# A change to a kernel

A Trainium2 kernel in raw Bass. Each change is traced through the code before it is run; then its result is given, and at the end why.

## The inputs

From the reference program:

~~~python
D_MODEL = 1024
BATCH = 1
SEQ = 1024
DEPTH = 1
CHUNK = 64
HEAD_DIM = 64
N_HEADS_A = 8
N_KV_A = 2
GROUP_A = N_HEADS_A // N_KV_A
N_HEADS_B = 8
WIDTH_A = N_HEADS_A * HEAD_DIM
KV_WIDTH_A = N_KV_A * HEAD_DIM
WIDTH_B = N_HEADS_B * HEAD_DIM
MIX_WIDTH = WIDTH_A + WIDTH_B
WINDOW = 128
WIN_CHUNKS = WINDOW // CHUNK
BAND = WIN_CHUNKS * CHUNK
NUM_BUCKETS = 32
MAX_DISTANCE = 128
Q_BLOCK = 128
EPS = 1e-6
NEG_INF = -1e30
IN_SIZES = (WIDTH_A, KV_WIDTH_A, KV_WIDTH_A, WIDTH_A, WIDTH_B, WIDTH_B, WIDTH_B, WIDTH_B, N_HEADS_B)
IN_WIDTH = sum(IN_SIZES)
SPLITS = tuple(int(v) for v in np.cumsum(IN_SIZES)[:-1])
kernel_name = "hymba_swa_sinks_fox_gated_hybrid"
_drawn_inputs = setup_inputs
def setup_inputs(seed: int = 0) -> dict:
    key = jax.random.key(seed)
    ks = jax.random.split(key, 12)
    f32 = jnp.float32
    x = jax.random.normal(ks[0], (BATCH, SEQ, D_MODEL), f32)
    norm_gain = 1.0 + 0.05 * jax.random.normal(ks[1], (DEPTH, D_MODEL), f32)
    w_in = jax.random.normal(ks[2], (DEPTH, D_MODEL, IN_WIDTH), f32) * D_MODEL ** -0.5
    b_forget = 1.0 + 0.1 * jax.random.normal(ks[3], (DEPTH, N_HEADS_B), f32)
    q_norm_a = 1.0 + 0.05 * jax.random.normal(ks[4], (DEPTH, HEAD_DIM), f32)
    k_norm_a = 1.0 + 0.05 * jax.random.normal(ks[5], (DEPTH, HEAD_DIM), f32)
    q_norm_b = 1.0 + 0.05 * jax.random.normal(ks[6], (DEPTH, HEAD_DIM), f32)
    k_norm_b = 1.0 + 0.05 * jax.random.normal(ks[7], (DEPTH, HEAD_DIM), f32)
    sinks = 0.5 * jax.random.normal(ks[8], (DEPTH, N_HEADS_A), f32)
    rel_bias_table = 0.5 * jax.random.normal(ks[9], (NUM_BUCKETS, N_HEADS_A), f32)
    w_out = jax.random.normal(ks[10], (DEPTH, MIX_WIDTH, D_MODEL), f32) * MIX_WIDTH ** -0.5
    return {"x": x, "norm_gain": norm_gain, "w_in": w_in, "b_forget": b_forget,
            "q_norm_a": q_norm_a, "k_norm_a": k_norm_a, "q_norm_b": q_norm_b, "k_norm_b": k_norm_b,
            "sinks": sinks, "rel_bias_table": rel_bias_table, "w_out": w_out}
def setup_inputs(seed=0):
    import zlib
    import numpy as np
    out = dict(_drawn_inputs(seed))
    spreads = {}
    factors = {'b_forget': 4.281,
     'q_norm_a': 8.0,
     'k_norm_a': 8.0,
     'q_norm_b': 6.853,
     'k_norm_b': 7.403,
     'sinks': 8.0,
     'rel_bias_table': 2.797}
    for name, (base, spread) in spreads.items():
        noise = np.random.default_rng([zlib.crc32(name.encode()), seed]).standard_normal(out[name].shape)
        drawn = base * np.exp(spread * noise) if base else spread * noise
        out[name] = __import__('jax').numpy.asarray(drawn.astype(out[name].dtype))
    for name, factor in factors.items():
        out[name] = (out[name] * factor).astype(out[name].dtype)
    return out
~~~

## The kernel

This version passes the check below. Parts that the changes do not touch are left out, as marked.

~~~python
from contextlib import ExitStack
import numpy as np
import concourse.bass as bass
from concourse import mybir
F32 = mybir.dt.float32
F32R = mybir.dt.float32r
BF16 = mybir.dt.bfloat16
ALU = mybir.AluOpType
ACT = mybir.ActivationFunctionType
AX = mybir.AxisListType
P = 128
SEQ = 1024
DM = 1024
HD = 64
NH = 8
WID = NH * HD
NT = SEQ // P
NK = DM // P
NP = NH // 2
PAIR = 2 * HD
CHUNK = 64
KEYS_A = 192
BUCKETS = 32
# ... lines 24 to 26 left out
KV = 2 * 2 * HD
QA, KA, GA, QB, KB, VB, GB, FB = 0, 512, 768, 1280, 1792, 2304, 2816, 3328
# ... lines 29 to 34 stand in the diff
    with ExitStack() as ctx:
        at = [16512]
        def place(name, shape, dt, offset=None):
            size = int(np.prod(shape[1:])) * (2 if dt == BF16 else 4)
            o = at[0] if offset is None else offset
            if offset is None:
                at[0] += (size + 31) // 32 * 32
            return nc.alloc_sbuf_tensor_at(name, shape, dt, offset=o)
# ... lines 43 to 46 left out
        def sem(name):
            return ctx.enter_context(nc.semaphore(name))
        r_hhi, r_hlo = region(32768), region(32768)
        r_w = region(32768)
        r_raw = region(16384)
        r_qk = region(3 * 16384)
        r_vb = region(16384)
        r_ka = region(8192)
        r_vabias = region(4096 + 6176)
        r_work = region(12288)
# ... lines 57 to 60 left out
        w_raw = place("w_raw", [P, NK, 512], F32, r_raw)
        qkT = place("qkT", [P, 3, NP, SEQ], F32, r_qk)
        v_b = place("v_b", [P, NT, WID], F32, r_vb)
        kTa = place("kTa", [P, 2, SEQ], F32, r_ka)
        v_a = place("v_a", [P, NT, PAIR], F32, r_vabias)
        bias_a = place("bias_a", [P, NH, KEYS_A + 1], F32, r_vabias + 4096)
# ... lines 67 to 69 left out
        toep = place("toep", [P, NH, KEYS_A], F32, r_qk + 32768 + 8192)
        toep_row = place("toep_row", [NH, TOEP], F32, r_qk + 32768 + 8192 + 6144)
        fz = place("fz", [NH, SEQ], F32, r_qk + 16384)
        fe = place("fe", [NH, SEQ], F32, r_qk + 16384 + 4096)
        f_ones = place("f_ones", [NH, SEQ], F32, r_qk + 16384 + 8192)
        c_row = place("c_row", [NH, SEQ], F32, r_qk + 16384 + 12288)
        sq = place("sq", [P, 2, 512], F32, r_work)
# ... lines 77 to 87 stand in the diff
        k_hi0 = place("k_hi0", [P, 2, 512], F32R, r_raw + 4096)
        k_lo0 = place("k_lo0", [P, 2, 512], F32R, r_vabias + 4096)
# ... lines 90 to 95 left out
        c_keys = place("c_keys", [P, 2, SEQ], F32, r_raw + 8192)
        prob_big = place("prob_big", [P, 2, SEQ], F32, r_work)
        prob_small = place("prob_small", [P, 2, SEQ // 2], F32, r_work + 8192)
# ... lines 99 to 102 left out
        yT_hi = place("yT_hi", [P, 2, NK, P], F32R, r_vb)
        yT_lo = place("yT_lo", [P, 2, NK, P], F32R, r_vb + 8192)
# ... lines 105 to 107 left out
        flip = place("flip", [P, P], F32, r_vb + 2048)
        ident_h = place("ident_h", [P, P], BF16)
        mask_h = place("mask_h", [P, P], BF16)
        hot = place("hot", [BUCKETS, TOEP], F32, r_vb)
        bf = place("bf", [P, NH], F32, r_vb + 3072)
        table = place("table", [BUCKETS, NH], F32, r_vb + 3584)
# ... lines 114 to 120 left out
        sink = columns(NH)
        eps_t = columns(1)
        x_ss, x_rt, x_rs = columns(NT), columns(NT), columns(NT)
        ss, rt, rs = (columns(2 * NH).rearrange("p (t h) -> p t h", t=2) for _ in range(3))
# ... lines 125 to 130 stand in the diff
        def scores_b(u):
            b = 0 if u % 2 == 0 else 2 + (u // 2) % 2
            return ps[:, b:b + 2 - u % 2, :].rearrange("p b s -> p (b s)")
        def slot_b(u):
            return 8 * ((u // 8) % 2) + TILE_B[u % 8]
        def is_last(p):
            return isinstance(p, int) and p == NP
        s_x = [sem(f"x_in{i}") for i in range(4)]
        s_gain = sem("gain_in")
        s_w = [sem("w_half0_in"), sem("w_half1_in")]
        s_small, s_bf = sem("small_in"), sem("forget_bias_in")
        s_hot = sem("hot_in")
        s_toepw, s_toepr, s_cw = sem("toep_out"), sem("toep_in"), sem("c_out")
        s_ck, s_wo = sem("c_keys_in"), sem("wo_in")
        s_xr = [sem("x_res_in0"), sem("x_res_in1")]
        s_o = [sem("out_stored0"), sem("out_stored1")]
        s_cst, s_zero = sem("constants_set"), sem("consts_base")
        s_xsq, s_xrt, s_xrs, s_xn = sem("x_squared"), sem("x_root"), sem("x_rstd"), sem("x_normed")
        s_xT, s_hhi, s_hlo = sem("x_turned"), sem("hT_hi_set"), sem("hT_lo_set")
        s_whi, s_wlo, s_wused = sem("w_hi_set"), sem("w_lo_set"), sem("w_slice_used")
        s_proj, s_evac = sem("projected"), sem("projection_read")
        s_sq, s_ss, s_rt, s_rs = sem("squared"), sem("squares_summed"), sem("root_set"), sem("rstd_set")
        s_T, s_Te = sem("qk_turned"), sem("qk_stored")
        s_gsc = sem("gains_scaled")
        s_f, s_fT, s_fa, s_fd = sem("f_tok_set"), sem("f_turned"), sem("f_act"), sem("f_dve")
# ... lines 156 to 162 stand in the diff
        s_PT0, s_PT1 = sem("probs_turned0"), sem("probs_turned1")
        s_pa, s_pd = sem("probs_T_by_act"), sem("probs_T_by_dve")
        s_O, s_y = sem("pv_made"), sem("y_written")
        s_ee, s_dt, s_rd = sem("sink_exp"), sem("denominator_set"), sem("denominator_inverted")
        s_yo, s_ga = sem("y_unscaled"), sem("y_a_gated")
        s_wohi, s_wolo = sem("wo_hi_set"), sem("wo_lo_set")
        s_yT, s_yhi, s_ylo = sem("y_turned"), sem("yT_hi_set"), sem("yT_lo_set")
        s_op, s_osb = sem("out_made"), sem("out_added")
# ... lines 171 to 176 left out
        def _(sp):
# ... lines 178 to 181 left out
            def load_w(n, half):
                if n >= 1:
                    sp.wait_ge(s_wlo, NK * (n - 1) + 4 * half + 4)
                c = chunk_cols(n)
                sp.dma_start(w_raw[:, 4 * half:4 * half + 4, :],
                             w_in[512 * half:512 * half + 512, c:c + 512].rearrange("(k p) c -> p k c", p=P)
                             ).then_inc(s_w[half], 16)
            load_x(0)
            sp.dma_start(gain_row[:, :], norm_gain.partition_broadcast(P)).then_inc(s_gain, 16)
            for half in range(2):
                rows = w_in[512 * half:512 * half + 512, :]
                sp.dma_start(w_raw[:, 4 * half:4 * half + 4, 0:KV],
                             rows[:, KA:KA + KV].rearrange("(k p) c -> p k c", p=P)).then_inc(s_w[half], 16)
                sp.dma_start(w_raw[:, 4 * half:4 * half + 4, KV:KV + NH],
                             rows[:, FB:FB + NH].rearrange("(k p) c -> p k c", p=P)).then_inc(s_w[half], 16)
# ... lines 197 to 200 left out
            for i, gain in enumerate((q_norm_a, q_norm_b, k_norm_b, k_norm_a)):
                twice = bass.AP(tensor=gain.tensor, offset=0, ap=[[0, 2], [1, HD], [1, 1]])
                sp.dma_start(g_raw[:, i:i + 1], twice).then_inc(s_small, 16)
            sp.dma_start(sink[:, :], sinks.partition_broadcast(P)).then_inc(s_small, 16)
# ... lines 205 to 208 left out
            load_w(1, 0)
            load_w(1, 1)
# ... lines 211 to 213 left out
            spread = bass.AP(tensor=toep_dram.tensor, offset=0, ap=[[1, P], [TOEP, NH], [1, KEYS_A]])
            sp.dma_start(toep[:, :, :], spread).then_inc(s_toepr, 16)
            sp.wait_ge(s_fd, 4)
# ... lines 217 to 228 stand in the diff
                        src = qkT[head_rows(r), which, bass.ds(p, 1), :].rearrange("p a (c s) -> p (a c) s", c=2)
                        sp.dma_start(dst[head_rows(half), :, :], src).then_inc(s_st[r], 16)
                sp.dma_start(c_keys[:, r:r + 1, :], c_dram[bass.ds(p * 2 + r, 1), :].partition_broadcast(P)
                             ).then_inc(s_st[r], 16)
            def load_wo(k):
                sp.dma_start(wo_raw[:, :], w_out[bass.ds(k * P, P), :]).then_inc(s_wo, 16)
# ... lines 235 to 253 stand in the diff
            stage_b(0, 0)
            load_wo(0)
# ... lines 256 to 258 left out
            with sp.Fori(1, NP) as p:
                sp.wait_ge(s_L, p * 16 + 57)
# ... lines 261 to 263 left out
                sp.wait_ge(s_L, p * 16 + 65)
# ... lines 265 to 267 left out
            sp.wait_ge(s_wolo, NK - 1)
            load_wo(NK - 1)
# ... lines 270 to 276 stand in the diff
                if t >= 1:
                    sp.wait_ge(s_osb, 2 * (t - 1) + 2)
                    sp.dma_start(out[(t - 1) * P:t * P, :], o_sb[:, (t - 1) % 2, :]).then_inc(s_o[(t - 1) % 2], 16)
            for b in range(2):
                c = slice(512 * b, 512 * b + 512)
# ... lines 282 to 286 left out
        def _(pool):
# ... lines 288 to 294 left out
                                    base=-(P - 1), pattern=[[1, P]], channel_multiplier=1).then_inc(s_cst, 1)
            nc.gpsimd.affine_select(out=mask_h[:, :], in_=mask_h[:, :], compare_op=ALU.is_ge, fill=BIG,
# ... lines 297 to 306 stand in the diff
                    pool.wait_ge(semaphore, q)
                    pool.reg_add(q, q, step)
# ... lines 309 to 315 stand in the diff
                nc.gpsimd.tensor_tensor(low, q_raw[HD:P, :, :], f32(low), ALU.subtract).then_inc(s_qlo, 1)
                wait_next(s_qlo, q_los, 1, r + 1 if known else None)
            def split_wo(k):
                hi, lo = (w[:, bass.ds(k, 1), :].rearrange("p a c -> p (a c)") for w in (wo_hi, wo_lo))
                wait_next(s_wo, parts, 16, 16 * (k + 1) if isinstance(k, int) else None)
# ... lines 321 to 327 left out
            with pool.Fori(1, NP) as p:
# ... lines 329 to 334 left out
        def _(act):
            def split_hi(n, cols, ks):
                for k in ks:
# ... lines 338 to 345 left out
                    nc.scalar.copy(w_hi[:, k, 0:cols], w_raw[:, k, 0:cols]).then_inc(s_whi, 1)
            def square_x(t):
# ... lines 348 to 353 left out
                nc.scalar.activation(x_rt[:, t:t + 1], x_ss[:, t:t + 1], ACT.Sqrt, scale=1.0 / DM,
                                     bias=eps_t[:, 0:1]).then_inc(s_xrt, 1)
# ... lines 356 to 360 left out
            def norm_roots(j, t, groups):
                act.wait_ge(s_proj, j + 1)
                if not (isinstance(j, int) and j < 2):
                    act.wait_ge(s_ss, j - 1)
                nc.scalar.activation(sq[:, t % 2, 0:groups * HD], ps[:, t % BANKS, 0:groups * HD],
                                     ACT.Square).then_inc(s_sq, 1)
                act.wait_ge(s_ss, j + 1)
                nc.scalar.activation(rt[:, t % 2, 0:groups], ss[:, t % 2, 0:groups], ACT.Sqrt, scale=1.0 / HD,
                                     bias=eps_t[:, 0:1]).then_inc(s_rt, 1)
            def store_ka(j):
                act.wait_ge(s_T, j + 1)
                nc.scalar.activation(kTa[:, :, j * P:(j + 1) * P],
                                     ps[:, 4 + j % 2, 0:2 * P].rearrange("p (g c) -> p g c", g=2),
                                     ACT.Copy, scale=g_sc[:, 3:4]).then_inc(s_Te, 1)
            def store_qk(which, j, t):
                act.wait_ge(s_T, j + 1)
                nc.scalar.activation(qkT[:, bass.ds(which, 1), :, t * P:(t + 1) * P].rearrange("p a b c -> p (a b) c"),
                                     ps[:, 4 + t % 2, :].rearrange("p (g c) -> p g c", g=NP),
                                     ACT.Copy, scale=g_sc[:, bass.ds(which, 1)]).then_inc(s_Te, 1)
# ... lines 380 to 399 left out
            for t in range(NT):
# ... lines 401 to 405 left out
                if t < LAG:
                    store_ka(NT - LAG + t)
                else:
                    store_qk(0, NT + t - LAG, t - LAG)
                if t == 3:
                    act.wait_ge(s_fd, 2)
                    nc.scalar.activation(fe[:, :], fe[:, :], ACT.Exp).then_inc(s_fa, 1)
                    act.wait_ge(s_fa, 1)
                    nc.scalar.activation(fe[:, :], fe[:, :], ACT.Ln, bias=1.0).then_inc(s_fa, 1)
            act.wait_ge(s_cw, 16)
            with act.Fori(2, 4) as n:
                for t in range(NT):
# ... lines 418 to 423 left out
                    if t < LAG:
                        store_qk(n - 2, j - LAG, NT - LAG + t)
                    else:
                        store_qk(n - 1, j - LAG, t - LAG)
            def exp_scores(p, u, base, pr, slot):
# ... lines 429 to 462 stand in the diff
                if t == NT - 1:
                    split_hi(6, 512, [NK - 1])
                act.wait_ge(s_proj, 5 * NT + t + 1)
                if t >= 2:
                    act.wait_ge(s_evac, 5 * NT + t - 1)
# ... lines 468 to 470 left out
                    split_high(0, 0, 1)
                if t == NT - 2:
# ... lines 473 to 487 stand in the diff
            with act.Fori(1, NP) as p:
                attend_b(p, range(-8, 8))
# ... lines 490 to 492 left out
            for t in range(NT):
                for b in range(2):
# ... lines 495 to 497 left out
                    nc.scalar.copy(yT_hi[:, t % 2, 4 * b:4 * b + 4, :],
                                   ps[:, 4 + b, :].rearrange("p (k c) -> p k c", k=4)).then_inc(s_yhi, 1)
        @block.vector
        def _(dve):
            nc.vector.memset(eps_t[:, :], EPS).then_inc(s_gsc, 1)
            def scale_gains():
                dve.wait_ge(s_small, 80)
                nc.vector.tensor_scalar(g_sc[:, 0:2], g_raw[:, 0:2], -(HD ** -0.5), None, ALU.mult)
                nc.vector.tensor_copy(g_sc[:, 2:4], g_raw[:, 2:4])
                nc.vector.tensor_scalar(bias_a[:, :, KEYS_A], sink[:, :], -1.0, None, ALU.mult).then_inc(s_gsc, 1)
# ... lines 508 to 512 left out
            def norm_x(t):
# ... lines 514 to 518 left out
                nc.vector.scalar_tensor_tensor(out=xs[:, t % 4, :], in0=xs[:, t % 4, :], scalar=x_rs[:, t:t + 1],
                                               in1=gain_row[:, :], op0=ALU.mult, op1=ALU.mult).then_inc(s_xn, 1)
# ... lines 521 to 526 left out
            def rstd(j, t, groups):
                dve.wait_ge(s_sq, j + 1)
                nc.vector.tensor_reduce(ss[:, t % 2, 0:groups],
                                        sq[:, t % 2, 0:groups * HD].rearrange("p (g d) -> p g d", d=HD),
                                        AX.X, ALU.add).then_inc(s_ss, 1)
# ... lines 532 to 534 left out
            def scaled(j, t):
                rstd(j, t, NH)
                dve.wait_ge(s_T, j - 3)
                nc.vector.tensor_tensor(qn[:, t % 4, :].rearrange("p (g d) -> p g d", d=HD),
                                        ps[:, t % BANKS, :].rearrange("p (g d) -> p g d", d=HD),
                                        rs[:, t % 2, :].unsqueeze(2).to_broadcast([P, NH, HD]),
                                        ALU.mult).then_inc(s_evac, 1)
            def chunk0_tile(j):
                rstd(j, j, 2)
                nc.vector.tensor_copy(v_a[:, j, :], ps[:, j % BANKS, P:2 * P])
                nc.vector.tensor_tensor(f_tok[:, j, :], ps[:, j % BANKS, KV:KV + NH], bf[:, :], ALU.add).then_inc(s_f, 1)
                if j >= 4:
                    dve.wait_ge(s_T, j - 3)
                for twice in range(2):
                    last = nc.vector.tensor_tensor(
# ... lines 550 to 552 left out
                last.then_inc(s_evac, 1)
            for s in range(NT + 2):
# ... lines 555 to 565 left out
                if s == 4:
                    dve.wait_ge(s_tb, 1)
                    nc.vector.tensor_scalar(toep_row[:, :], ps[0:NH, 5, 0:TOEP], -1.0, None,
                                            ALU.mult).then_inc(s_tbe, 1)
# ... lines 570 to 575 left out
            for t in range(NT):
# ... lines 577 to 581 left out
                if t == 1:
                    for half in range(2):
                        dve.wait_ge(s_fT, half + 1)
                        last = nc.vector.tensor_copy(fz[:, half * 512:half * 512 + 512], ps[0:NH, 6 + half, :])
                    last.then_inc(s_fd, 1)
                    dve.wait_ge(s_fd, 1)
                    nc.vector.scalar_tensor_tensor(out=fe[:, :], in0=fz[:, :], scalar=-1.0, in1=fz[:, :],
                                                   op0=ALU.mult, op1=ALU.min).then_inc(s_fd, 1)
                    nc.vector.memset(f_ones[:, :], 1.0)
                if t == 4:
# ... lines 592 to 595 left out
                    nc.vector.tensor_tensor_scan(c_row[:, :], f_ones[:, :], fz[:, :], 0.0,
                                                 ALU.mult, ALU.add).then_inc(s_fd, 1)
                if t in (4, 5):
                    for i in range(2 * (t - 4), 2 * (t - 4) + 2):
                        dve.wait_ge(s_fl, i + 1)
                        nc.vector.tensor_copy(bias_a[:, 2 * i:2 * i + 2, 0:KEYS_A],
                                              ps[:, 6 + i % 2, 0:2 * KEYS_A].rearrange("p (h s) -> p h s", h=2)
                                              ).then_inc(s_fle, 1)
                if t == 5:
                    dve.wait_ge(s_fle, 4)
                    nc.vector.memset(bias_a[0:CHUNK, :, 2 * CHUNK:3 * CHUNK], BIG).then_inc(s_bias, 1)
                    nc.vector.memset(bias_a[CHUNK:P, :, 0:CHUNK], BIG).then_inc(s_bias, 1)
            with dve.Fori(2, 4) as n:
                for t in range(NT):
                    if t == NT - 1:
                        split_lo(n + 1, 512, [NK - 1])
# ... lines 612 to 618 stand in the diff
                dve.wait_ge(s_S, scored)
                dve.reg_add(scored, scored, 1)
# ... lines 621 to 665 stand in the diff
                                        ALU.subtract).then_inc(s_klo, 1)
            for t in range(NT):
# ... lines 668 to 670 left out
                nc.vector.tensor_copy(v_b[:, t, :], ps[:, t % BANKS, :]).then_inc(s_evac, 1)
                if t == NT - 2:
                    split_lo(5, 512, range(NK - 1))
            for t in range(2 * NT):
# ... lines 675 to 678 left out
                if t < NT:
                    yt = qkT[:, 0, :, t * P:(t + 1) * P]
                    e3 = e.rearrange("p (a s) -> p a s", a=NP)
                    nc.vector.tensor_tensor(yt, yt, e3, ALU.mult).then_inc(s_ga, 1)
                    dve.wait_ge(s_ga, t + 1)
                    nc.vector.tensor_tensor(yt, ps[:, t % BANKS, :].rearrange("p (a s) -> p a s", a=NP), yt,
                                            ALU.mult).then_inc(s_evac, 1)
                else:
                    nc.vector.tensor_tensor(gate_b[:, t - NT, 0:WID], ps[:, t % BANKS, :], e,
                                            ALU.mult).then_inc(s_evac, 1)
# ... lines 689 to 692 left out
                    split_lo(6, 512, range(NK - 1))
            def finish_b(p, g):
# ... lines 695 to 704 stand in the diff
                dve.wait_ge(s_yo, p * 4 + (g + 1))
                gate = own(gate_b[:, :, bass.ds(pair * PAIR + r * HD, HD)])
# ... lines 707 to 714 stand in the diff
                for u in units:
                    lead = isinstance(p, int) and u >= 0
                    if u % 4 == 3 and not (lead and u < 7):
# ... lines 718 to 726 stand in the diff
                        mx[:, slot_b(u):slot_b(u) + 1]).then_inc(s_L, 1)
                    if u % 2 == 0 and not (lead and u < 2):
# ... lines 729 to 731 left out
            dve.wait_ge(s_evac, 7 * NT)
            attend_b(0, range(8))
            with dve.Fori(1, NP) as p:
# ... lines 735 to 738 left out
            for t in range(NT + 1):
# ... lines 740 to 745 left out
                if t >= 1:
# ... lines 747 to 750 left out
                    for b in range(2):
                        dve.wait_ge(s_op, 2 * r + b + 1)
                        nc.vector.tensor_tensor(o_sb[:, r % 2, 512 * b:512 * b + 512], ps[:, 2 * (r % 2) + b, :],
                                                x_res[:, r % 2, 512 * b:512 * b + 512], ALU.add).then_inc(s_osb, 1)
        @block.tensor
        def _(pe):
            def turn(dst, src):
                return nc.tensor.transpose(dst, src, ident[:, :])
            def turn_x(t):
# ... lines 760 to 762 left out
                for b in range(2):
                    if t >= 1:
                        pe.wait_ge(s_hlo, 2 * (t - 1) + b + 1)
                    for k in range(4):
                        last = turn(ps[:, 6 + b, k * P:(k + 1) * P], xs[:, t % 4, (4 * b + k) * P:(4 * b + k + 1) * P])
                    last.then_inc(s_xT, 1)
            def project(n, t, j, cols, first):
                if not (first and t < BANKS):
                    pe.wait_ge(s_evac, j - BANKS + 1)
# ... lines 772 to 781 left out
            def turn_qk(j, t, blocks, early=False):
                pe.wait_ge(s_evac, j + 1)
                if not early:
                    pe.wait_ge(s_Te, j - 1)
                for g in range(blocks):
                    last = turn(ps[:, 4 + t % 2, g * P:(g + 1) * P], qn[:, t % 4, g * P:(g + 1) * P])
                last.then_inc(s_T, 1)
            for s in range(NT + 1):
# ... lines 790 to 794 left out
                if s >= 1:
# ... lines 796 to 800 left out
                    if s - 1 >= LAG:
                        turn_qk(s - 1 - LAG, s - 1 - LAG, 2, early=(s - 1 - LAG < 2))
            for t in range(NT):
                j = NT + t
                project(1, t, j, 512, False)
                if t < LAG:
                    turn_qk(j - LAG, NT - LAG + t, 2)
                else:
                    turn_qk(j - LAG, t - LAG, NP)
                if t == 0:
                    pe.wait_ge(s_f, NT)
                    for i in range(NT):
                        last = turn(ps[0:NH, 6 + i // 4, (i % 4) * P:(i % 4 + 1) * P], f_tok[:, i, :])
                        if i % 4 == 3:
                            last.then_inc(s_fT, 1)
                if t in (3, 5):
# ... lines 817 to 819 left out
                    for i in range(t - 3, t - 1):
                        if t == 5:
                            pe.wait_ge(s_fle, i - 1)
                        nc.tensor.matmul(ps[:, 6 + i % 2, 0:2 * KEYS_A], flip[:, :],
                                         toep[:, 2 * i:2 * i + 2, :].rearrange("p h s -> p (h s)"),
                                         start=True, stop=True).then_inc(s_fl, 1)
            with pe.Fori(2, 4) as n:
                for t in range(NT):
# ... lines 828 to 885 stand in the diff
            def scores_b_made(p, u, lead):
                r, i = (u // 8) % 2, TILE_B[u % 8]
                if u % 8 == 0:
                    pe.wait_ge(s_qlo, p * 2 + (u // 8 + 1))
                    pe.wait_ge(s_klo, p * 4 + (2 * (u // 8) + 2))
# ... lines 891 to 897 stand in the diff
                    w = min(512, n - c)
                    for k in (k_hi, k_lo):
                        nc.tensor.matmul(banks[:, c:c + w], q, k[r][:, c // 512, 0:w],
                                         start=(k is k_hi), stop=(k is k_lo))
                nc.tensor.matmul(banks[:, i * P:n], ident_h[:, :], mask_h[:, :],
# ... lines 903 to 925 stand in the diff
                    last = nc.tensor.matmul(o, pT_b[:, u % 2, k, :], v_b[:, k, bass.ds(pair * PAIR, PAIR)],
                                            start=(k == 0), stop=(k == i))
                last.then_inc(s_O, 1)
# ... lines 929 to 937 left out
            with pe.Fori(1, NP) as p:
# ... lines 939 to 945 left out
            def turn_y(t):
                for b in range(2):
                    if t >= 1:
                        pe.wait_ge(s_ylo, 2 * (t - 1) + b + 1)
# ... lines 950 to 956 stand in the diff
                    turn_y(t + 1)
# ... lines 958 to 970 left out
def bucket_one_hot():
    rel = np.arange(TOEP) - (KEYS_A - 1)
    half, exact = BUCKETS // 2, BUCKETS // 4
    n = np.abs(rel)
    f = np.float32
    large = exact + (np.log(np.maximum(n, 1).astype(f) / f(exact)) / f(np.log(16.0)) * f(half - exact)).astype(np.int32)
    bucket = np.where(rel > 0, half, 0) + np.where(n < exact, n, np.minimum(large, half - 1))
# ... lines 978 to 995 left out
~~~

## The check

Each version is built for the chip and then run in the instruction-level simulator with its race detector on. The run must end, and the outputs must be finite and agree with the reference within bounds. A version can fail by a data race, a semaphore race, a deadlock, NaN or inf, wrong values, a read of memory that it has not written, or a refusal by the build. The simulator fills memory that was never written with NaN and refuses most reads of bytes that still belong to an earlier tile.

## Change 1, to the kernel above

~~~diff
--- before.py
+++ after.py
@@ -29,6 +29,10 @@
 CHUNKS = [QA, QB, KB, VB, GA, GB]
 BANKS = 4
 TILE_B = [7, 1, 5, 3, 6, 0, 4, 2]
+TILES_A = NP * NT
+SCORES_A = 2 * TILES_A
+TURNS_A = TILES_A // 2
+BATCHES_A = TILES_A // 4
 LAG = 2
 def hybrid_layer(nc, x, norm_gain, w_in, b_forget, q_norm_a, k_norm_a, q_norm_b, k_norm_b,
                  sinks, rel_table, w_out, one_hot, toep_dram, c_dram, out):
@@ -77,11 +81,9 @@
         qn = place("qn", [P, 4, 512], F32, r_work + 4096)
         ge = place("ge", [P, 2, 512], F32, r_work)
         gate_b = place("gate_b", [P, NT, 1024], F32, r_hhi)
-        stq_a = place("stq_a", [P, SEQ], F32, r_vb)
-        stk_a = place("stk_a", [P, SEQ], F32, r_vb + 4096)
-        prob_a = place("prob_a", [P, 4, 256], F32, r_work)
-        pT_a = place("pT_a", [P, 4, 256], F32, r_vb + 8192)
-        stb_a = place("stb_a", [P, 2, KEYS_A + 1], F32, r_vb + 12288)
+        v_diag = place("v_diag", [P, 2 * NT, 2, PAIR], F32, r_vb)
+        prob_a = place("prob_a", [P, 4, 3 * PAIR], F32, r_raw)
+        pT_a = place("pT_a", [P, 4, 3 * PAIR], F32, r_raw + 6144)
         hT_spare = place("hT_spare", [P, NT, 2, 512], F32, r_hhi)
         q_raw = hT_spare[:, 0:2, 1, :]
         q_hl0 = place("q_hl0", [P, 2, 512], F32R, r_raw)
@@ -125,6 +127,9 @@
         mx, den, rd, es = (small[:, 16 * i:16 * i + 16] for i in range(4))
         dt_ = columns(16)
         ps = nc.alloc_psum_tensor("ps", [P, 8, 512], F32)
+        def head_probs(u, h):
+            c0 = 0 if u % NT else 1
+            return prob_a[:, u % 4, :].rearrange("p (c w k) -> p c w k", c=3, w=2)[:, c0:3, h, :]
         def prob_b(u):
             n = (TILE_B[u % 8] + 1) * P
             return (prob_big if u % 2 == 0 else prob_small)[:, (u // 2) % 2, 0:n]
@@ -156,7 +161,7 @@
         s_tb, s_tbe, s_fl, s_fle, s_bias = (sem("toep_row_made"), sem("toep_row_set"), sem("bias_flipped"),
                                             sem("bias_read"), sem("bias_masked"))
         s_ge, s_gd = sem("gate_exp"), sem("gate_chain")
-        s_padz = sem("prob_pad_zero")
+        s_vz, s_vd = sem("v_diag_zero"), sem("v_diag_set")
         s_st = [sem("head0_staged"), sem("head1_staged")]
         s_khi, s_klo, s_qhi, s_qlo = sem("k_hi_set"), sem("k_lo_set"), sem("q_hi_set"), sem("q_lo_set")
         s_S, s_L, s_E = sem("scores_made"), sem("scores_biased"), sem("exponentials_set")
@@ -217,12 +222,6 @@
             sp.dma_start(c_dram, c_row[:, :]).then_inc(s_cw, 16)
             def head_rows(r):
                 return slice(r * HD, (r + 1) * HD)
-            def stage_a(p, r):
-                rows = head_rows(r)
-                for dst, src in ((stq_a[rows, :], qkT[rows, 0, bass.ds(p, 1), :]),
-                                 (stk_a[rows, :], kTa[rows, bass.ds(p // 2, 1), :]),
-                                 (stb_a[:, r, :], bias_a[:, bass.ds(p * 2 + r, 1), :])):
-                    sp.dma_start(dst, src.rearrange("p a s -> p (a s)")).then_inc(s_st[r], 16)
             def stage_b(p, r):
                 for half in range(2):
                     for dst, which in ((k_raw[r], 2), (q_raw, 1)):
@@ -235,19 +234,19 @@
             for n in range(2, 4):
                 load_w(n, 0)
                 load_w(n, 1)
-            sp.wait_ge(s_Te, 2 * NT)
-            sp.wait_ge(s_bias, 2)
-            stage_a(0, 0)
-            stage_a(0, 1)
-            for n in range(4, 6):
+            sp.wait_ge(s_vz, 1)
+            for odd in range(2):
+                for kv in range(2):
+                    src = v_a[head_rows(odd), :, head_rows(kv)]
+                    for half in range(2):
+                        dst = v_diag[head_rows(half), :, kv, head_rows(half)].rearrange("p (t o) d -> p t o d", o=2)
+                        sp.dma_start(dst[:, :, odd, :], src).then_inc(s_vd, 16)
+            load_w(4, 0)
+            load_w(4, 1)
+            sp.wait_ge(s_O, TILES_A)
+            for n in range(5, 7):
                 load_w(n, 0)
                 load_w(n, 1)
-            with sp.Fori(1, NP) as p:
-                for r in range(2):
-                    sp.wait_ge(s_L, p * 16 + (8 * r - 8))
-                    stage_a(p, r)
-            load_w(6, 0)
-            load_w(6, 1)
             sp.wait_ge(s_cw, 16)
             sp.wait_ge(s_wlo, 7 * NK)
             sp.wait_ge(s_proj, 6 * NT + 2)
@@ -270,7 +269,7 @@
             for t in range(NT):
                 if t == 0:
                     for r in range(2):
-                        sp.wait_ge(s_st[r], (48 + 80) * NP)
+                        sp.wait_ge(s_st[r], 80 * NP)
                 if t >= 2:
                     sp.wait_ge(s_osb, 2 * (t - 2) + 2)
                 sp.dma_start(x_res[:, t % 2, :], x[t * P:(t + 1) * P, :]).then_inc(s_xr[t % 2], 16)
@@ -297,10 +296,10 @@
                                     base=0, pattern=[[-1, P]], channel_multiplier=1).then_inc(s_cst, 1)
             pool.wait_ge(s_cst, 3)
             nc.gpsimd.tensor_copy(ident_h[:, :], ident[:, :]).then_inc(s_cst, 1)
-            pool.wait_ge(s_ss, 4 * NT)
-            nc.gpsimd.memset(prob_a[:, :, 0:CHUNK], 0.0).then_inc(s_padz, 1)
+            pool.wait_ge(s_bias, 2)
+            nc.gpsimd.memset(v_diag[:, :, :, :], 0.0).then_inc(s_vz, 1)
             parts, staged0, staged1, q_his, q_los = (pool.alloc_register(n) for n in ("wo_parts", "staged0", "staged1", "q_his", "q_los"))
-            for q, first in ((parts, 32), (staged0, 48 * NP + 160), (staged1, 48 * NP + 160), (q_his, 3), (q_los, 3)):
+            for q, first in ((parts, 32), (staged0, 160), (staged1, 160), (q_his, 3), (q_los, 3)):
                 pool.reg_mov(q, first)
             def wait_next(semaphore, q, step, known):
                 if known is None:
@@ -309,7 +308,7 @@
                 else:
                     pool.wait_ge(semaphore, known)
             def split_q(r, known=True):
-                wait_next(s_st[r], (staged0, staged1)[r], 80, 48 * NP + 80 if known else None)
+                wait_next(s_st[r], (staged0, staged1)[r], 80, 80 if known else None)
                 nc.gpsimd.tensor_copy(q_hl[r], q_raw).then_inc(s_qhi, 1)
                 wait_next(s_qhi, q_his, 1, r + 1 if known else None)
                 low = q_hl[r][HD:P, :, :]
@@ -429,34 +428,28 @@
                 act.wait_ge(s_L, p * 16 + (base + u + 1))
                 nc.scalar.activation(pr, pr, ACT.Exp, scale=-1.0, bias=mx[:, slot:slot + 1],
                                      accum_out=den[:, slot:slot + 1]).then_inc(s_E, 1)
-            def exp_sink(p, g):
-                nc.scalar.activation(es[:, 4 * g:4 * g + 4], mx[:, 4 * g:4 * g + 4], ACT.Exp,
-                                     bias=sink[:, bass.ds(p * 2 + g // 2, 1)]).then_inc(s_ee, 1)
-            def store_probs_a(p, u, first):
-                act.wait_ge(s_PT0, p * 8 + (u // 2 + 1))
-                if not (first and u < 4):
-                    act.wait_ge(s_O, p * 16 + (u - 3))
-                o = 0 if u % 8 else P
-                nc.scalar.copy(pT_a[:, u % 4, o:256], ps[:, 4, o:256]).then_inc(s_pa, 1)
-            def attend_a(p, first):
-                for s in range(16):
-                    if s % 2 == 0 and not (first and s < 2):
-                        store_probs_a(p, s - 2, first)
-                    c0 = 0 if s % 8 else CHUNK
-                    exp_scores(p, s, 0, prob_a[:, s % 4, CHUNK + c0:256], s)
-                    if first and s < LAG:
-                        store_qk(2, 4 * NT - LAG + s, NT - LAG + s)
-                    if s % 4 == 0 and s > 0:
-                        exp_sink(p, s // 4 - 1)
-                    if s == 0 and not first:
-                        exp_sink(p - 1, 3)
-            attend_a(0, True)
-            with act.Fori(1, NP) as p:
-                attend_a(p, False)
-            store_probs_a(NP, -2, False)
-            exp_sink(NP - 1, 3)
+            def store_probs_a(u):
+                act.wait_ge(s_PT0, u // 2 + 1)
+                if u >= 4:
+                    act.wait_ge(s_O, u - 3)
+                o = 0 if u % NT else P
+                nc.scalar.copy(pT_a[:, u % 4, o:3 * P], ps[:, 4, o:3 * P]).then_inc(s_pa, 1)
+            for s in range(TILES_A + 2):
+                if s % 2 == 0 and s >= 2:
+                    store_probs_a(s - 2)
+                if s < TILES_A:
+                    for h in range(2):
+                        exp_scores(0, 2 * s + h, 0, head_probs(s, h), (2 * s + h) % 16)
+                if s < LAG:
+                    store_qk(2, 4 * NT - LAG + s, NT - LAG + s)
+                if s % 4 == 0 and s >= 4:
+                    b = s // 4 - 1
+                    for h in range(2):
+                        own = slice(8 * (b % 2) + h, 8 * (b % 2) + 8, 2)
+                        head = 2 * (b // 2) + h
+                        nc.scalar.activation(es[:, own], mx[:, own], ACT.Exp, bias=sink[:, head:head + 1]).then_inc(s_ee, 1)
             def split_high(p, r, half):
-                act.wait_ge(s_st[r], p * 80 + (48 * NP + 80))
+                act.wait_ge(s_st[r], p * 80 + 80)
                 nc.scalar.copy(k_hi[r][:, half, :], k_raw[r][:, half, :]).then_inc(s_khi, 1)
             split_hi(5, 512, range(NK))
             for t in range(2 * NT):
@@ -473,15 +466,15 @@
                     split_hi(6, 512, range(NK - 1))
             def store_probs_b(p, u):
                 nb = min(4, TILE_B[u % 8] + 1)
-                act.wait_ge(s_PT0, p * 16 + (32 + u + 1))
-                act.wait_ge(s_O, p * 16 + (64 + u - 1))
+                act.wait_ge(s_PT0, p * 16 + (TURNS_A + u + 1))
+                act.wait_ge(s_O, p * 16 + (TILES_A + u - 1))
                 nc.scalar.copy(pT_b[:, u % 2, 0:nb, :],
                                ps[:, 4, 0:nb * P].rearrange("p (k c) -> p k c", k=nb)).then_inc(s_pa, 1)
             def attend_b(p, units):
                 for u in units:
                     if not (u in (0, 1) and isinstance(p, int)):
                         store_probs_b(p, u - 2)
-                    exp_scores(p, u, 64, prob_b(u), slot_b(u))
+                    exp_scores(p, u, SCORES_A, prob_b(u), slot_b(u))
                     if u % 8 in (4, 5) and not is_last(p):
                         split_high(p, 0 if u < 0 else 1, u % 2)
             attend_b(0, range(8))
@@ -612,7 +605,6 @@
                     scaled(n * NT + t, t)
                     if t == NT - 2:
                         split_lo(n + 1, 512, range(NK - 1))
-            dve.wait_ge(s_padz, 1)
             scored = dve.alloc_register("scored")
             dve.reg_mov(scored, 1)
             def next_scores():
@@ -621,45 +613,40 @@
             def head_of(which, p, r):
                 return (qkT[:, which, bass.ds(p, 1), :].rearrange("p a s -> p (a s)")
                         .rearrange("p (t c) -> p t c", c=PAIR)[:, :, r * HD:(r + 1) * HD])
-            def finish_a(p, g):
-                c = slice(4 * g, 4 * g + 4)
-                dve.wait_ge(s_ee, p * 4 + (g + 1))
+            def finish_a(b):
+                c = slice(8 * (b % 2), 8 * (b % 2) + 8)
+                dve.wait_ge(s_ee, 2 * b + 2)
                 nc.vector.tensor_tensor(dt_[:, c], den[:, c], es[:, c], ALU.add).then_inc(s_dt, 1)
-                dve.wait_ge(s_dt, p * 4 + (g + 1))
+                dve.wait_ge(s_dt, b + 1)
                 nc.vector.reciprocal(rd[:, c], dt_[:, c]).then_inc(s_rd, 1)
-                dve.wait_ge(s_rd, p * 4 + (g + 1))
-                if g == 0:
-                    dve.wait_ge(s_st[1], p * 48 + 48)
-                dve.wait_ge(s_O, p * 16 + (4 * g + 4))
-                o = ps[:, 6 + g % 2, :].rearrange("p (t c) -> p t c", t=4)[:, :, bass.ds((p // 2) * HD, HD)]
-                nc.vector.tensor_tensor(head_of(0, p, g // 2)[:, 4 * (g % 2):4 * (g % 2) + 4, :], o,
-                                        rd[:, c].unsqueeze(2).to_broadcast([P, 4, HD]), ALU.mult).then_inc(s_y, 1)
-            def attend_a(p, first):
-                for s in range(16):
-                    if s % 4 == 0 and not (first and s < 8):
-                        finish_a(p if s >= 8 else p - 1, (s // 4 - 2) % 4)
-                    r, c0 = s // 8, 0 if s % 8 else CHUNK
-                    if s % 8 == 0:
-                        dve.wait_ge(s_st[r], p * 48 + 48)
-                    if not (first and s < 4):
-                        dve.wait_ge(s_PT0 if s % 2 == 0 else s_PT1, p * 8 + ((s - 4) // 2 + 1))
-                    next_scores()
-                    nc.vector.tensor_tensor_reduce(
-                        prob_a[:, s % 4, CHUNK + c0:256], ps[:, s % 4, c0:KEYS_A], stb_a[:, r, c0:KEYS_A],
-                        1.0, stb_a[:, r, KEYS_A:KEYS_A + 1], ALU.add, ALU.min, mx[:, s:s + 1]).then_inc(s_L, 1)
-                    if s % 2 == 1 and not (first and s < 2):
-                        store_probs_a(p, s - 2, first)
-            def store_probs_a(p, u, first):
-                dve.wait_ge(s_PT1, p * 8 + (u // 2 + 1))
-                if not (first and u < 4):
-                    dve.wait_ge(s_O, p * 16 + (u - 3))
-                nc.vector.tensor_copy(pT_a[:, u % 4, :], ps[:, 5, 0:256]).then_inc(s_pd, 1)
-            attend_a(0, True)
-            with dve.Fori(1, NP) as p:
-                attend_a(p, False)
-            finish_a(NP - 1, 2)
-            store_probs_a(NP, -1, False)
-            finish_a(NP - 1, 3)
+                dve.wait_ge(s_rd, b + 1)
+                dve.wait_ge(s_O, 4 * b + 4)
+                y = qkT[:, 0, b // 2, 512 * (b % 2):512 * (b % 2) + 512]
+                nc.vector.tensor_tensor(y.rearrange("p (c d) -> p c d", d=HD),
+                                        ps[:, 6 + b % 2, :].rearrange("p (c d) -> p c d", d=HD),
+                                        rd[:, c].unsqueeze(2).to_broadcast([P, 8, HD]), ALU.mult).then_inc(s_y, 1)
+            for s in range(TILES_A + 3):
+                if s % 4 == 3 and s >= 7:
+                    finish_a(s // 4 - 1)
+                if s < TILES_A:
+                    c0 = 0 if s % NT else CHUNK
+                    if s >= 4:
+                        dve.wait_ge(s_PT0 if s % 2 == 0 else s_PT1, (s - 4) // 2 + 1)
+                    for h in range(2):
+                        head, slot = 2 * (s // NT) + h, (2 * s + h) % 16
+                        scores, bias = (a.rearrange("p (c k) -> p c k", k=CHUNK) for a in (
+                            ps[:, s % 4, KEYS_A * h + c0:KEYS_A * (h + 1)], bias_a[:, head, c0:KEYS_A]))
+                        next_scores()
+                        nc.vector.tensor_tensor_reduce(
+                            head_probs(s, h), scores, bias, 1.0, bias_a[:, head, KEYS_A:KEYS_A + 1],
+                            ALU.add, ALU.min, mx[:, slot:slot + 1]).then_inc(s_L, 1)
+                if s % 2 == 1 and 3 <= s < TILES_A + 2:
+                    u = s - 2
+                    dve.wait_ge(s_PT1, u // 2 + 1)
+                    if u >= 4:
+                        dve.wait_ge(s_O, u - 3)
+                    nc.vector.tensor_copy(pT_a[:, u % 4, :], ps[:, 5, 0:3 * P]).then_inc(s_pd, 1)
+            finish_a(BATCHES_A - 1)
             def split_low(p, r, half):
                 dve.wait_ge(s_khi, p * 4 + (2 * r + half + 1))
                 nc.vector.tensor_tensor(k_lo[r][:, half, :], k_raw[r][:, half, :], f32(k_hi[r][:, half, :]),
@@ -695,10 +682,10 @@
                 pair, r, odd = p if g >= 0 else p - 1, (g // 2) % 2, 1 - g % 2
                 def own(tiles):
                     return tiles.rearrange("p (t o) d -> p t o d", o=2)[:, :, odd, :]
-                dve.wait_ge(s_O, p * 16 + (64 + 4 * g + 4))
+                dve.wait_ge(s_O, p * 16 + (TILES_A + 4 * g + 4))
                 d, q = (a[:, 8 * r:8 * r + 8].rearrange("p (t o) -> p t o", o=2)[:, :, odd] for a in (den, rd))
                 nc.vector.reciprocal(q, d).then_inc(s_rd, 1)
-                dve.wait_ge(s_rd, p * 4 + (4 * NP + g + 1))
+                dve.wait_ge(s_rd, p * 4 + (BATCHES_A + g + 1))
                 o = ps[:, 6 + g % 2, :].rearrange("p (t c) -> p t c", t=4)[:, :, r * HD:(r + 1) * HD]
                 y = own(head_of(1, pair, r))
                 nc.vector.tensor_tensor(y, o, q.unsqueeze(2).to_broadcast([P, 4, HD]), ALU.mult).then_inc(s_yo, 1)
@@ -707,8 +694,8 @@
                 nc.vector.tensor_tensor(y, y, gate, ALU.mult).then_inc(s_y, 1)
             def store_probs_b(p, u):
                 nb = TILE_B[u % 8] - 3
-                dve.wait_ge(s_PT1, p * 8 + (32 + u // 2 + 1))
-                dve.wait_ge(s_O, p * 16 + (64 + u - 1))
+                dve.wait_ge(s_PT1, p * 8 + (TURNS_A + u // 2 + 1))
+                dve.wait_ge(s_O, p * 16 + (TILES_A + u - 1))
                 nc.vector.tensor_copy(pT_b[:, u % 2, 4:4 + nb, :],
                                       ps[:, 5, 0:nb * P].rearrange("p (k c) -> p k c", k=nb)).then_inc(s_pd, 1)
             def attend_b(p, units):
@@ -718,9 +705,9 @@
                         finish_b(p, (u - 7) // 4)
                     r, n = (u // 8) % 2, (TILE_B[u % 8] + 1) * P
                     if not (lead and u < 4):
-                        dve.wait_ge(s_PT0, p * 16 + (32 + u - 3))
+                        dve.wait_ge(s_PT0, p * 16 + (TURNS_A + u - 3))
                         if u % 2 == 0:
-                            dve.wait_ge(s_PT1, p * 8 + (32 + u // 2 - 1))
+                            dve.wait_ge(s_PT1, p * 8 + (TURNS_A + u // 2 - 1))
                     next_scores()
                     nc.vector.tensor_tensor_reduce(
                         prob_b(u), scores_b(u)[:, 0:n], c_keys[:, r, 0:n], 1.0, 3e38, ALU.add, ALU.min,
@@ -828,58 +815,50 @@
                     j = n * NT + t
                     project(n, t, j, 512, False)
                     turn_qk(j - LAG, (t - LAG) % NT, NP)
-            def scores_a(p, u, first):
-                r, t = u // 8, u % 8
+            def scores_a(u):
+                p, t = u // NT, u % NT
                 k0, c0 = (t * P - CHUNK, 0) if t else (0, CHUNK)
-                if t == 0:
-                    pe.wait_ge(s_st[r], p * 48 + 48)
-                if first and u < 4:
+                if u < 4:
                     pe.wait_ge(s_evac, 3 * NT + 5 + u)
                 else:
-                    pe.wait_ge(s_L, p * 16 + (u - 3))
-                nc.tensor.matmul(ps[:, u % 4, c0:KEYS_A], stq_a[r * HD:(r + 1) * HD, t * P:(t + 1) * P],
-                                 stk_a[r * HD:(r + 1) * HD, k0:(t + 1) * P],
-                                 start=True, stop=True).then_inc(s_S, 1)
-            def turn_probs_a(p, u, first):
-                pe.wait_ge(s_E, p * 16 + (u + 1))
-                if first and u < 2:
+                    pe.wait_ge(s_L, 2 * u - 6)
+                for h in range(2):
+                    rows = slice(h * HD, (h + 1) * HD)
+                    nc.tensor.matmul(ps[:, u % 4, KEYS_A * h + c0:KEYS_A * (h + 1)], qkT[rows, 0, p, t * P:(t + 1) * P],
+                                     kTa[rows, p // 2, k0:(t + 1) * P], start=True, stop=True).then_inc(s_S, 1)
+            def turn_probs_a(u):
+                pe.wait_ge(s_E, 2 * u + 2)
+                if u < 2:
                     pe.wait_ge(s_Te, 4 * NT - 1 + u)
                 else:
-                    pe.wait_ge(s_pa if u % 2 == 0 else s_pd, p * 8 + u // 2)
-                for b in range(0 if u % 8 else 1, 2):
-                    last = turn(ps[:, 4 + u % 2, b * P:(b + 1) * P], prob_a[:, u % 4, b * P:(b + 1) * P])
+                    pe.wait_ge(s_pa if u % 2 == 0 else s_pd, u // 2)
+                for c in range(0 if u % NT else 1, 3):
+                    last = turn(ps[:, 4 + u % 2, c * P:(c + 1) * P], prob_a[:, u % 4, c * P:(c + 1) * P])
                 last.then_inc(s_PT0 if u % 2 == 0 else s_PT1, 1)
-            def weigh_a(p, u, first):
-                t = u % 8
-                pe.wait_ge(s_pa if u % 2 == 0 else s_pd, p * 8 + (u // 2 + 1))
-                g = (u // 4) % 4
-                if u % 4 == 0 and not (first and u < 8):
-                    pe.wait_ge(s_y, p * 4 + (u // 4 - 1))
-                for b in range(0 if t else 1, 2):
-                    last = nc.tensor.matmul(ps[:, 6 + g % 2, (u % 4) * PAIR:(u % 4 + 1) * PAIR],
-                                            pT_a[:, u % 4, b * P:(b + 1) * P], v_a[:, t - 1 + b, :],
-                                            start=(b == 0 or t == 0), stop=(b == 1))
+            def weigh_a(u):
+                p, t, b = u // NT, u % NT, u // 4
+                pe.wait_ge(s_pa if u % 2 == 0 else s_pd, u // 2 + 1)
+                if u % 4 == 0 and b >= 2:
+                    pe.wait_ge(s_y, b - 1)
+                if u == 0:
+                    pe.wait_ge(s_vd, 128)
+                c0 = 0 if t else 1
+                for c in range(c0, 3):
+                    last = nc.tensor.matmul(ps[:, 6 + b % 2, (u % 4) * PAIR:(u % 4 + 1) * PAIR],
+                                            pT_a[:, u % 4, c * P:(c + 1) * P], v_diag[:, 2 * t - 1 + c, p // 2, :],
+                                            start=(c == c0), stop=(c == 2))
                 last.then_inc(s_O, 1)
-            def attend_a(p, first):
-                for s in range(16):
-                    if not (first and s == 2):
-                        scores_a(p, s, first)
-                    if first and s == 1:
-                        scores_a(p, 2, first)
-                    if first and s < 2:
-                        turn_qk(4 * NT - 2 + s, NT - 2 + s, NP)
-                    else:
-                        turn_probs_a(p, s - 2, first)
-                    if not (first and s < 4):
-                        weigh_a(p, s - 4, first)
-            attend_a(0, True)
-            with pe.Fori(1, NP) as p:
-                attend_a(p, False)
-            for u in (-2, -1):
-                turn_probs_a(NP, u, False)
-                weigh_a(NP, u - 2, False)
-            for u in (-2, -1):
-                weigh_a(NP, u, False)
+            for s in range(TILES_A + 3):
+                if s < TILES_A and s != 2:
+                    scores_a(s)
+                if s == 1:
+                    scores_a(2)
+                if s < LAG:
+                    turn_qk(4 * NT - LAG + s, NT - LAG + s, NP)
+                elif s < TILES_A + 2:
+                    turn_probs_a(s - 2)
+                if s >= 3:
+                    weigh_a(s - 3)
             with pe.Fori(4, 7) as n:
                 for t in range(NT):
                     project(n, t, n * NT + t, 512, False)
@@ -891,7 +870,7 @@
                 if lead and u in (0, 1, 3):
                     pe.wait_ge(s_evac, 7 * NT - 2 + (u + 1) // 2)
                 else:
-                    pe.wait_ge(s_L, p * 16 + (64 + u - (1 if u % 2 == 0 else 3)))
+                    pe.wait_ge(s_L, p * 16 + (SCORES_A + u - (1 if u % 2 == 0 else 3)))
                 q = q_hl[r][:, i // 4, (i % 4) * P:(i % 4 + 1) * P]
                 n, banks = (i + 1) * P, scores_b(u)
                 for c in range(0, n, 512):
@@ -903,23 +882,23 @@
                                  start=False, stop=True, skip_group_check=True).then_inc(s_S, 1)
             def turn_probs_b(p, u):
                 nb = TILE_B[u % 8] + 1
-                pe.wait_ge(s_E, p * 16 + (64 + u + 1))
-                pe.wait_ge(s_pa, p * 16 + (32 + u))
+                pe.wait_ge(s_E, p * 16 + (SCORES_A + u + 1))
+                pe.wait_ge(s_pa, p * 16 + (TURNS_A + u))
                 for k in range(min(4, nb)):
                     last = turn(ps[:, 4, k * P:(k + 1) * P], prob_b(u)[:, k * P:(k + 1) * P])
                 last.then_inc(s_PT0, 1)
                 if nb > 4:
-                    pe.wait_ge(s_pd, p * 8 + (32 + u // 2))
+                    pe.wait_ge(s_pd, p * 8 + (TURNS_A + u // 2))
                     for k in range(4, nb):
                         last = turn(ps[:, 5, (k - 4) * P:(k - 3) * P], prob_b(u)[:, k * P:(k + 1) * P])
                     last.then_inc(s_PT1, 1)
             def weigh_b(p, u):
                 i = TILE_B[u % 8]
-                pe.wait_ge(s_pa, p * 16 + (32 + u + 1))
+                pe.wait_ge(s_pa, p * 16 + (TURNS_A + u + 1))
                 if i > 3:
-                    pe.wait_ge(s_pd, p * 8 + (32 + u // 2 + 1))
+                    pe.wait_ge(s_pd, p * 8 + (TURNS_A + u // 2 + 1))
                 if u % 4 == 0:
-                    pe.wait_ge(s_y, p * 4 + (4 * NP + u // 4 - 1))
+                    pe.wait_ge(s_y, p * 4 + (BATCHES_A + u // 4 - 1))
                 pair = p if u >= 0 else p - 1
                 o = ps[:, 6 + (u // 4) % 2, (i // 2) * PAIR:(i // 2 + 1) * PAIR]
                 for k in range(i + 1):
@@ -950,7 +929,7 @@
                     for k in range(4):
                         last = turn(ps[:, 4 + b, k * P:(k + 1) * P], qkT[:, b, k, t * P:(t + 1) * P])
                     last.then_inc(s_yT, 1)
-            pe.wait_ge(s_y, 8 * NP)
+            pe.wait_ge(s_y, BATCHES_A + 4 * NP)
             turn_y(0)
             for t in range(NT):
                 if t + 1 < NT:
~~~

### Trace

1. Hunks in order.
   - Constants: TILES_A=32, SCORES_A=64, TURNS_A=16, BATCHES_A=8.
   - Buffers: `stq_a`, `stk_a` and `stb_a` go. `v_diag` takes r_vb; `prob_a` and `pT_a` move to r_raw and r_raw+6144. `head_probs` is a strided view.
   - Semaphores: `s_padz` is replaced by `s_vz` and `s_vd`.
   - SP: `stage_a` is removed, eight v_diag DMAs are added, and load_w(5), load_w(6) follow `s_O`. The `s_st` totals shrink.
   - Pool: memset of v_diag after `s_bias`; new register starts.
   - ACT: unrolled attention A with two heads per tile. DVE: `finish_a` takes 8 columns, and the tile loop does two reduces per bank.
   - PE: two score matmuls per bank, three transposes, three v_diag matmuls. The offsets of B are replaced by the new constants on ACT, DVE and PE.

2. Space and overlays. `v_diag` is 16·2·128·4 = 16384 bytes, exactly r_vb. `prob_a` is 4·384·4 = 6144 bytes and `pT_a` the same, ending at 12288 of r_raw's 16384. Does the memset hit live `flip`, `hot`, `bf` or `table`? It follows `pool.wait_ge(s_bias, 2)`. DVE raises that after `s_fle` 4, hence after the flip matmuls, and it is past its `bf` reads in chunk 0. This closes.

3. r_raw is also `w_raw`. Can load_w(4) or its splits meet `prob_a`? In the DVE loop `split_lo(n + 1, ...)` at n=3 finishes chunk 4 before the first reduce writes `prob_a`. The split bodies are left out, but the low half is taken from the high half, as `s_wlo` gates the refill of w_raw. load_w(5) follows `sp.wait_ge(s_O, TILES_A)`: 32 weighings, each after its transpose, exponential and pT copy. Closed by that wait.

4. v_diag contents. Eight DMAs give 128, which is `pe.wait_ge(s_vd, 128)`. Chunk 2t+odd comes from `v_a[head_rows(odd), t, kv]`, placed in both diagonal blocks; the rest is zero. For t=3 weigh reads chunks 5, 6, 7, and keys start at 3·128−64 = 320 = 5·64. For t=0, c=1,2 gives chunks 0 and 1. The head pair p uses kv p//2, matching a group of four. The DMAs wait `s_vz`, so the memset and the v_a writes precede them. The values hold.

5. Probability blocks. Block c holds head 0 then head 1, 64 keys each, so a transposed block times the diagonal gives columns 0:64 for head 0 and 64:128 for head 1. At t=0 block 0 is never written: transposes start at c=1, ACT copies from o=P (u=0, 8, 16, 24 are even, so ACT), and weigh starts at c0=1. No unwritten read arises. Each group of 128 columns in bank 6+b%2 starts after the previous one ends, so clearing of written-bits harms nothing.

6. finish_a and counts. b=0: slots 0..7, `s_ee` ≥ 2, `s_O` ≥ 4; y goes to tiles 0..3 of pair 0, whose queries were read before. b=7: `s_ee` 16, `s_O` 32. Totals after A are s_S 64, s_L 64, s_E 64, PT0 16, PT1 16, pa 16, pd 16, O 32, y 8, rd 8. The B waits start from these; SP's unchanged `p * 16 + 57` at p=1 is 73 = 64+9. `s_st` is five DMAs, 80. These agree.

7. Does a cycle of waits appear? DVE at s=7 runs finish_a(0): it needs `s_ee` 2 (ACT step 4) and `s_O` 4 (PE step 6, weigh(3)). That needs `s_pd` 2, copied by DVE at s=5. PE step 6 needs s_L 6, set at DVE s=2. At s=31 finish_a(6) needs weigh(27) at PE step 30, fed by the DVE copy at s=29. After the loop finish_a(7) needs weigh(31) at PE step 34, fed by DVE's copy at s=33. No cycle.

8. Reuse of mx, den, es. DVE writes mx for tile 4b+8 after finish_a(b) at s=4b+7, which waits ACT's sink exponentials. ACT's den for that tile waits the later s_L. es of batch b+2 follows likewise. Closed by `dve.wait_ge(s_ee, 2 * b + 2)`.

9. Score banks. PE writes, for h in 0 and 1, `ps[:, u % 4, KEYS_A * h + c0:KEYS_A * (h + 1)]`, each with `.then_inc(s_S, 1)`. Tile u=5: h=0 fills bank 1 columns 0:192 and raises s_S to 11; h=1 fills bank 1 columns 192:384 and raises it to 12. The only waits precede both matmuls (`s_L` ≥ 4); none stands between them.

10. DVE side for s=5. `next_scores()` is inside the h loop, with `dve.wait_ge(s_S, scored)` and a step of 1. For h=0 scored is 11, so the reduce reads bank 1 columns 0:192 once only the first matmul is done. What keeps the second matmul, still writing bank 1, from that read? Nothing: DVE waits for 12 only before its second reduce, and PE waits for no s_L between heads. The `s_PT1` wait at this step concerns tile 1. The same holds at u=0 (s_S 1 against 2), and at u=31 (63 against 64).

11. Are disjoint columns enough? The Trainium skill's PSUM page says that a TensorE write and a VectorE read in one bank and 32-partition quadrant at once collide, even at disjoint columns, and tells the author to guard by bank. Both operands cover all 128 partitions. The removed code put each score matmul alone in its bank with one s_S, so its reader waited for all writes there. The pair is therefore unordered.

12. A second hazard in the same lines: h=0 contracts rows 0:64 and h=1 rows 64:128, so two row tiles write one bank back to back. The PSUM page says different row tiles may not access one bank at the same time and leaves the ordering to software. No wait separates them.

13. Other operands: the reduce uses [P, 2 or 3, 64] views with equal shapes on all three. PE reads qkT and kTa directly after the `s_Te` waits of the chunk-3 turns, which cover every chunk-1 store. GpSimd touches SBUF only.

14. Weighing: arithmetic, counts and overlays hold; no hang or unwritten read is found. The bank conflict of steps 9 to 11 is unordered on every tile, starting with tile 0, and step 12 adds to it. The forecast is a data race reported on a PSUM score bank; the doubt is whether the detector treats disjoint columns of a bank as a conflict.

Verdict before the run: it fails with a data race (chance of passing: 22 in 100).

### Result

The version failed with a data race.

~~~text
PsumBankConflict: PSUM bank conflict (core 0): PE WRITE(ps) and the earlier PE WRITE(ps) both use PSUM bank 0, partitions 0-31, and nothing orders them: the earlier instruction is PE instruction #950 and engine PE is only synchronized with PE instructions through #893. PSUM collision: two Tensor Engine matmuls from different row tiles (stationary operands at SBUF partitions 0 and 64, tiling mode 64x128) write the same PSUM bank quadrant (partitions 0-127 and 0-127) without ordering. The PE array runs different row tiles of one tiling mode concurrently; on trn2 this is NRT error 1004 (PSUM_COLLISION) at 4 or more fp32 columns per matmul and silently wrong sums at 1-2 columns.
Prior Instruction I-3678 :  PE Matmult wait:S[projection_read]>=29 out=[dt.float32@ps_set+64:[[4096, 128], [1, 128]]] in=[dt.float32@kTa_56_set:[[2048, 64], [1, 128]], dt.float32@qkT_54_set:[[12288, 64], [1, 128]]] start_tensor_calc=True stop_tensor_calc=True tile_size=(64, 128) tile_position=(0, 0)  update:S[scores_made]++1
Current Instruction I-3679 :  PE Matmult out=[dt.float32@ps_set+256:[[4096, 128], [1, 128]]] in=[dt.float32@kTa_56_set+131072:[[2048, 64], [1, 128]], dt.float32@qkT_54_set+786432:[[12288, 64], [1, 128]]] start_tensor_calc=True stop_tensor_calc=True tile_size=(64, 128) tile_position=(64, 0)  update:S[scores_made]++1
~~~

## Trying a fix

Step 12 found it: I-3678 (rows 0:64, `ps_set+64`) and I-3679 (rows 64:128, `ps_set+256`) are tile 0's two heads in bank 0, unordered on PE. PE must wait between heads; for steps 9 to 11, DVE must await both matmuls before its first reduce.

~~~diff
--- before.py
+++ after.py
@@ -633,9 +633,10 @@
                     if s >= 4:
                         dve.wait_ge(s_PT0 if s % 2 == 0 else s_PT1, (s - 4) // 2 + 1)
+                    next_scores()
+                    next_scores()
                     for h in range(2):
                         head, slot = 2 * (s // NT) + h, (2 * s + h) % 16
                         scores, bias = (a.rearrange("p (c k) -> p c k", k=CHUNK) for a in (
                             ps[:, s % 4, KEYS_A * h + c0:KEYS_A * (h + 1)], bias_a[:, head, c0:KEYS_A]))
-                        next_scores()
                         nc.vector.tensor_tensor_reduce(
                             head_probs(s, h), scores, bias, 1.0, bias_a[:, head, KEYS_A:KEYS_A + 1],
@@ -824,4 +825,6 @@
                     pe.wait_ge(s_L, 2 * u - 6)
                 for h in range(2):
+                    if h == 1:
+                        pe.wait_ge(s_S, 2 * u + 1)
                     rows = slice(h * HD, (h + 1) * HD)
                     nc.tensor.matmul(ps[:, u % 4, KEYS_A * h + c0:KEYS_A * (h + 1)], qkT[rows, 0, p, t * P:(t + 1) * P],
~~~

Head 1's matmul starts only after `s_S` reaches 2u+1, which head 0's matmul raises. DVE starts a tile only at 2u+2, and tile u+4 already waits for both `s_L` counts. Two `next_scores()` calls per tile keep the totals at 64, and no wait depends on a later DVE step, so no deadlock appears. Semaphore and buffer faults elsewhere could still have been hidden; the traced counts make that the smaller risk. Chance of passing: 84 in 100.

The patched version passed the check.

The run confirms that the patch cures the fault: the wait on `s_S` for 2u+1 orders head 1's matmul behind head 0's, though no chip ran it. It gives up the overlap of the two heads on PE, and that of head 0's reduce with head 1's matmul. The moved `next_scores()` calls close the pair of steps 9 to 11; no run tested either hunk alone, so the need for the second rests on the PSUM rule.

## Why change 1 failed

The deciding rule stands in the Trainium skill's PSUM page: different row tiles must not write one bank quadrant at once, disjoint columns or not. A chip would be harmed: that page measured error 1004 from four columns per matmul upward, and these write 128 or 192. In the kernel before the change each score matmul had its bank alone, with a wait on `s_evac` or `s_L` before it.

The trace in hindsight. The cause that the forecast put first was not the reported one: steps 9 to 11 and 14 put a TensorE write against the VectorE read, while the reported pair is two matmuls, which step 12 reached and step 14 named second.

The write-against-read pair is real by the PSUM page (s_S 1 against 2 at u=0), but no run reported it. The doubt over disjoint columns is settled by the run for two row tiles only. Step 3 rested on left-out split bodies.

To carry over. When a change places two matmuls of one tiling mode that each contract over only part of the 128 rows in one PSUM bank and quadrant, compare the start partitions of their stationary operands; starts of 0 and 64, as here, are different row tiles and need, for instance, separate banks, or a wait or an explicit drain between them, whatever columns they write.
